# A change to a kernel

A Trainium2 kernel in Tile for eight cores. Each change is traced through the code before it is run; then its result is given, and at the end why.

## The inputs

From the reference program:

~~~python
D_MODEL = 2048
BATCH = 1
SEQ = 256
DEPTH = 2
N_META = 16
EPS = 1e-6
ATT_HEADS = 8
QK_NOPE = 128
QK_ROPE = 64
V_DIM = 128
Q_LORA = 512
KV_LORA = 256
ROPE_THETA = 10000.0
Q_BLOCK = 128
ATT_WIDTH = ATT_HEADS * V_DIM
SSM_GROUP = 16
SSM_WIDTH = D_MODEL - ATT_WIDTH
SSM_GROUPS = SSM_WIDTH // SSM_GROUP
SSM_STATE = 64
DT_MIN = 1e-3
DT_MAX = 1e-1
MIX_WIDTH = ATT_WIDTH + SSM_WIDTH
IN_COLS = Q_LORA + KV_LORA + QK_ROPE + SSM_WIDTH
D_FF = 5632
N_EXPERTS = 8
TOP_K = 2
D_FF_EXPERT = 1408
N_DENSE = (DEPTH + 1) // 2
N_MOE = DEPTH // 2
kernel_name = "hybrid_mla_s5_moe_encoder"
F32 = jnp.float32
~~~

The reference program's inputs, by name, type and shape, before any split over the cores:

~~~text
x: bfloat16 [1, 256, 2048]
meta_tokens: bfloat16 [16, 2048]
mix_norm: bfloat16 [2, 2048]
w_in: bfloat16 [2, 2048, 1856]
q_norm: bfloat16 [2, 512]
w_uq: bfloat16 [2, 512, 1536]
kv_norm: bfloat16 [2, 256]
w_ukv: bfloat16 [2, 256, 2048]
ssm_lambda_re: bfloat16 [2, 2, 64, 64]
ssm_lambda_im: bfloat16 [2, 2, 64, 64]
ssm_log_step: bfloat16 [2, 2, 64]
ssm_b_re: bfloat16 [2, 2, 64, 64, 16]
ssm_b_im: bfloat16 [2, 2, 64, 64, 16]
ssm_c_re: bfloat16 [2, 2, 64, 16, 64]
ssm_c_im: bfloat16 [2, 2, 64, 16, 64]
ssm_d: bfloat16 [2, 1024]
ssm_w_glu: bfloat16 [2, 1024, 1024]
attn_out_norm: bfloat16 [2, 1024]
ssm_out_norm: bfloat16 [2, 1024]
w_out: bfloat16 [2, 2048, 2048]
ffn_norm: bfloat16 [2, 2048]
dense_w_gate: bfloat16 [1, 2048, 5632]
dense_w_up: bfloat16 [1, 2048, 5632]
dense_w_down: bfloat16 [1, 5632, 2048]
moe_router: bfloat16 [1, 2048, 8]
moe_w_gate: bfloat16 [1, 8, 2048, 1408]
moe_w_up: bfloat16 [1, 8, 2048, 1408]
moe_w_down: bfloat16 [1, 8, 1408, 2048]
final_norm: bfloat16 [2048]
~~~

## The kernel

This version passes the check below. Parts that the changes do not touch are left out, as marked.

~~~python
import math
import numpy as np
from concourse import mybir
import concourse.bass as bass
F16 = mybir.dt.float16
BF = mybir.dt.bfloat16
F32 = mybir.dt.float32
U16 = mybir.dt.uint16
ALU = mybir.AluOpType
AF = mybir.ActivationFunctionType
AX = mybir.AxisListType
L = 272
META = 16
EPS = 1e-6
G8 = [list(range(8))]
R1, R2, R3, S, P = 0, 45056, 90112, 114688, 136960
MAGIC = 12582912.0
TWO_PI = 6.283185
def input_shard_spec():
    c8 = ("core_a", "core_b", "hbm")
    return {
        "w_uq": (None, None, c8),
# ... lines 23 to 43 left out
def _rope_consts():
    inv = 10000.0 ** (-np.arange(0, 64, 2, dtype=np.float64) / 64)
    ang = inv[:, None] * np.arange(L, dtype=np.float64)[None, :]
    c, s = np.cos(ang), np.sin(ang)
    cs = np.concatenate([c, c, s, s], 0)
    cd = np.concatenate([c, c, c, c], 0)
    sd = np.concatenate([s, s, s, s], 0)
    return cs, cd, sd
def kernel(tc, ins, outs):
    nc = tc.nc
    out = outs[0]
    V, A, PE, GP, SP = nc.vector, nc.scalar, nc.tensor, nc.gpsimd, nc.sync
# ... lines 56 to 62 left out
    NT = np.stack([nE, nE, nF, nF]).reshape(1, -1).repeat(128, 0)
    NM = np.stack([nE, nF]).reshape(1, -1).repeat(128, 0)
# ... lines 65 to 70 left out
    c4 = np.concatenate([(kk_[:, None] < kk_[None, :]).astype(np.float16), np.ones((128, 128), np.float16), np.tile(kk_[None, :].astype(np.float16), (128, 1))], 1)
# ... lines 72 to 75 left out
    rows = np.arange(832)
# ... lines 77 to 85 left out
        for dup in range(2):
            sel[40 + j, dup * 64 + j] = 1
    for j in range(32):
        for dup in range(2):
# ... lines 90 to 92 left out
    with tc.manual_schedule(engines={mybir.EngineType.SP, mybir.EngineType.PE, mybir.EngineType.DVE, mybir.EngineType.Activation, mybir.EngineType.Pool}), tc.sbuf_pool(name="main", bufs=1) as pool, tc.psum_pool(name="ps", bufs=8) as pp:
        cnt = [0]
        def T(off, shape, dt, name):
            cnt[0] += 1
            return pool.tile(list(shape), dt, offset=off, name=f"{name}_{cnt[0]}", tag=f"{name}_{cnt[0]}")
        def PS():
            cnt[0] += 1
            return pp.tile([128, 512], F32, name="ps", tag="ps")
        def mm(o, l, r, st, sp):
            PE.matmul(o, lhsT=l, rhs=r, start=st, stop=sp)
        def warm(n):
            if not n:
                return
            wps = PS()
            for _ in range(n):
                mm(wps[:, :], I16[:], I16[:].unsqueeze(1).to_broadcast([128, 4, 128]), True, True)
        def xchg(dst, src, repeat=None, rearrange=None):
            with tc.collective(replica_groups=G8, shared_outs=[dst], sems=1) as cc:
                (recv,) = cc.sems
                inc = cc.remote_dma_broadcast_einops(dst.bitcast(U16), src.bitcast(U16), remote_sem=recv, repeat=repeat, rearrange=rearrange)
                cc.wait_inc(recv, inc, acquire=[dst])
        gdump = nc.dram_tensor("gdump", [16, 4], F16, kind="Internal")
        gcnt = [0]
        def gate(t):
            g = gcnt[0]
            gcnt[0] += 1
            SP.dma_start(out=gdump[g:g + 1, 0:2], in_=t)
        pof = [P + 57184]
        def small(shape, dt, name):
            n = int(np.prod(shape[1:])) * (4 if dt == F32 else 2)
            t = T(pof[0], shape, dt, name)
            pof[0] += (n + 31) // 32 * 32
            assert pof[0] <= 196608 - 512
            return t
# ... lines 127 to 129 left out
        lamt = T(R3 + 14336, [32, 2, 2, 64], BF, "lamt")
        ldt = small([128, 32], BF, "ldt")
        gm0 = small([128, 16], F32, "gm0")
        gb = T(R3 + 23680, [16, 128], BF, "gb")
        XS = R2 + 28672
# ... lines 135 to 138 left out
        SP.dma_start(out=xt[2][0:16, :], in_=ins["x"][0, 240:256, :])
        xq = T(R3 + 23040, [128, 256], BF, "xq")
        SP.dma_start(out=xq[:], in_=ins["x"][0, 240:256, :].rearrange("t (c f) -> (t c) f", c=8))
        A.dma_start(out=C2[:], in_=d_c2[:, :])
        A.dma_start(out=gb[:], in_=ins["mix_norm"][0].rearrange("(k p) -> k p", p=128))
        for i, nm in enumerate(("ssm_lambda_re", "ssm_lambda_im")):
            for dup in range(2):
                A.dma_start(out=lamt[:, i, dup, :], in_=ins[nm].rearrange("l d g p -> (l d g) p"))
        A.dma_start(out=ldt[:], in_=ins["ssm_log_step"].rearrange("l d g -> (l d g)").unsqueeze(0).to_broadcast([128, 32]))
        PH = C2[:, 0:4]
        NT4 = C2[:, 4:68].rearrange("p (tj d) -> p tj d", d=2)
        NM2 = C2[:, 68:100].rearrange("p (tj d) -> p tj d", d=2)
        RJ = C2[:, 100:135]
        SGN = C2[:, 135:136]
        HPI = C2[:, 136:137]
        MHALF = C2[:, 137:145]
        ident = C1[:, 0:128]
        CS = C1[:, 128:400]
        C3 = T(P + 1600, [128, 544], F32, "c3")
        COSD, SIND = C3[:, 0:272], C3[:, 272:544]
# ... lines 159 to 162 left out
        IBF = T(P + 4544, [128, 128], BF, "ibf")
        V.tensor_copy(IBF[:], ident)
        V.tensor_copy(I16[:], ident)
        H = T(P + 4800, [128, 2, L], F32, "h")
        smw = {}
        def load_win(l, part):
            w = smw.setdefault(l, {})
            if part == 0:
                w["win"] = T(S, [128, 16, 232], BF, "win")
            wi = ins["w_in"][l].rearrange("(k p) f -> p k f", p=128)
            for h in range(2):
                ks = slice(8 * h, 8 * h + 8)
                if part == 0:
                    SP.dma_start(out=w["win"][:, ks, 0:104], in_=wi[:, ks, bass.ds(pid * 104, 104)])
                else:
                    SP.dma_start(out=w["win"][:, ks, 104:232], in_=wi[:, ks, bass.ds(pid * 128 + 832, 128)])
# ... lines 179 to 191 left out
        def load_glu(l):
            w = smw[l]
            w["wglu"] = T(S + 15616, [128, 8, 128], BF, "wglu")
            SP.dma_start(out=w["wglu"][:], in_=ins["ssm_w_glu"][l].rearrange("(k p) f -> p k f", p=128))
            w["wout"] = T(S + 7424, [128, 16, 256], BF, "wout")
            for h in range(4):
                SP.dma_start(out=w["wout"][:, 4 * h:4 * h + 4, :], in_=ins["w_out"][l, 512 * h:512 * h + 512].rearrange("(k p) f -> p k f", p=128))
        rawt = [None] * 4
        def load_raw(i):
            nm = ("ssm_b_re", "ssm_b_im", "ssm_c_re", "ssm_c_im")[i]
            off = P + 36832 + 4096 * i if i < 2 else R3 + 14848 + 4096 * (i - 2)
            if i < 2:
                t = T(off, [32, 2, 1024], BF, "raw")
                for dup in range(2):
                    SP.dma_start(out=t[:, dup, :], in_=ins[nm].rearrange("l d g a b -> (l d g) (a b)"))
            else:
                t = T(off, [32, 16, 2, 64], BF, "raw")
                for dup in range(2):
                    SP.dma_start(out=t[:, :, dup, :], in_=ins[nm].rearrange("l d g a b -> (l d g) a b"))
            rawt[i] = t
        gsc = nc.dram_tensor("gsc", [2, 832], BF, kind="Internal")
# ... lines 213 to 224 left out
        def load_w0(k0, k1):
            for k in range(k0, k1):
                ksl = slice(128 * k, 128 * k + 128)
                SP.dma_start(out=W0[k // 8][:, k % 8, 0:704], in_=ins["dense_w_gate"][0, ksl, :])
                SP.dma_start(out=W0[k // 8][:, k % 8, 768:1408], in_=ins["dense_w_up"][0, ksl, 0:640])
        def load_w0_tail():
            for h in range(2):
                SP.dma_start(out=W0[h][:, :, 704:768], in_=ins["dense_w_up"][0, 1024 * h:1024 * h + 1024, 640:704].rearrange("(k p) f -> p k f", p=128))
# ... lines 233 to 236 left out
        mkb = small([128, 2], BF, "mkb")
        dtT = small([16, 2, 8], BF, "dtT")
        def load_prm():
            for l in range(2):
                SP.dma_start(out=prm_b[0:104, l, 0:1], in_=gsc[l, bass.ds(pid * 104, 104)].unsqueeze(1))
        def load_prm2():
            for l in range(2):
                SP.dma_start(out=prm_b[:, l, 1:2], in_=ins["attn_out_norm"][l].unsqueeze(1))
                SP.dma_start(out=prm_b[:, l, 2:3], in_=ins["ssm_out_norm"][l].unsqueeze(1))
                SP.dma_start(out=prm_b[:, l, 3:5], in_=ins["ffn_norm"][l].rearrange("(k p) -> p k", p=128))
                SP.dma_start(out=prm_b[:, l, 5:7], in_=ins["mix_norm"][l, bass.ds(pid * 256, 256)].rearrange("(k p) -> p k", p=128))
                SP.dma_start(out=dtT[:, l, :], in_=ins["ssm_d"][l].rearrange("(g c) -> c g", c=16))
# ... lines 249 to 262 left out
        def load_rest0():
            SP.dma_start(out=xo[0][0:16, :], in_=ins["meta_tokens"][:, bass.ds(pid * 256, 256)])
            SP.dma_start(out=xo[0][16:128, :], in_=ins["x"][0, 0:112, bass.ds(pid * 256, 256)])
            SP.dma_start(out=xo[1][:, :], in_=ins["x"][0, 112:240, bass.ds(pid * 256, 256)])
            SP.dma_start(out=xo[2][0:16, :], in_=ins["x"][0, 240:256, bass.ds(pid * 256, 256)])
            load_glu(0)
            SP.dma_start(out=wr[:], in_=ins["moe_router"][0, bass.ds(pid * 256, 256), :].rearrange("(k p) e -> p k e", p=128))
            SP.dma_start(out=e8[:], in_=d_e8[bass.ds(pid * 128, 128), :])
            load_prm2()
            load_w0(4, 16)
            load_w0_tail()
        lamT = small([128, 2, 32], F32, "lamT")
        RAW = T(R2 + 24576, [128, 4, 16, 32], F16, "RAW")
        dtv = small([128, 32], F32, "dtv")
        def ssm_lam():
            ps = PS()
            for i in range(2):
                mm(ps[:, 32 * i:32 * i + 32], lamt[:, i].rearrange("r a b -> r (a b)"), IBF[0:32, 0:32], True, True)
            mm(ps[:, 64:80], gb[:], IBF[0:16, 0:16], True, True)
            V.tensor_copy(lamT[:].rearrange("p a b -> p (a b)"), ps[:, 0:64])
            V.tensor_copy(gm0[:], ps[:, 64:80])
            A.activation(out=dtv[:], in_=ldt[:], func=AF.Exp)
        def ssm_raw(i):
            ps = PS()
            for c in range(16):
                if i < 2:
                    src = rawt[i][:].rearrange("r u (p c) -> r c (u p)", c=16)[:, c, :]
                else:
                    src = rawt[i][:, c].rearrange("r u p -> r (u p)")
                mm(ps[:, 32 * c:32 * c + 32], src, IBF[0:32, 0:32], True, True)
            A.copy(RAW[:, i].rearrange("p c r -> p (c r)"), ps[:])
        def build_ssm(l, B0, B):
            sl = slice(16 * l, 16 * l + 16)
            n = [0]
            def sm():
                n[0] += 64
                assert n[0] <= 1536
                return T(B0 + n[0] - 64, [128, 16], F32, "bs")
            def tt(o, a, b, op):
                V.tensor_tensor(out=o, in0=a, in1=b, op=op)
            def fl2(t):
                return t.rearrange("p a b -> p (a b)")
            ZA = B0 + 1536
# ... lines 306 to 310 left out
            def nfrac(o, a, t):
                V.tensor_scalar(out=t, in0=a, scalar1=MAGIC, scalar2=None, op0=ALU.add)
                V.scalar_tensor_tensor(out=o, in0=t, scalar=MAGIC, in1=a, op0=ALU.subtract, op1=ALU.subtract)
# ... lines 314 to 343 left out
            COS = T(P + 15776, [128, 16, 35], F32, "COS")
            SIN = T(P + 18016, [128, 16, 35], F32, "SIN")
            D0 = T(P + 20256, [128, 16, 35], F32, "D0")
            rcy = COS
            RE = GP if l else V
# ... lines 349 to 364 left out
            SE = GP
            def st(o, a, b, op):
                SE.tensor_tensor(out=o, in0=a, in1=b, op=op)
# ... lines 368 to 393 left out
            def pterm(o, ta, xa):
                tt(o, tT[:, ta].unsqueeze(2).to_broadcast(sh), xa.unsqueeze(1).to_broadcast(sh), ALU.mult)
            EG = T(ZA, [128, 8, 16, 16], F16, "EG")
            tmpb = T(ZA + 4096, [128, 8, 16, 16], F16, "tmpb")
            ET = T(P + 22496, [128, 16, 128], F16, "ET")
            Fm = T(P + 26592, [128, 8, 16, 16], F16, "Fm")
            F2 = T(P + 30688, [128, 128, 16], F16, "F2")
            M = T(P + 34784, [128, 8, 128], F16, "M")
# ... lines 402 to 426 left out
            KC = T(ZA, [128, 8, 240], F16, "KC")
# ... lines 428 to 448 left out
            for s in range(8 if l else 0):
                SP.dma_start(out=M[16 * s:16 * s + 16, :, :], in_=KC[0:16, :, (7 - s) * 16:(7 - s) * 16 + 128])
            yield
            for q in range(4):
                ps = PS()
                mm(ps[0:64, :], I16[:, 64:128], Fl[:, 512 * q:512 * q + 512], True, True)
                mm(ps[64:128, :], I16[:, 0:64], Fl[:, 512 * q:512 * q + 512], True, True)
                A.copy(F2l[:, 512 * q:512 * q + 512], ps[:])
            if l == 0:
                for q in range(4):
                    ps = PS()
                    for s in range(8):
                        mm(ps[:, 0:256].rearrange("p (j c) -> p j c", j=2), Z16[:, 112 - 16 * s:240 - 16 * s], KC[:, 2 * q:2 * q + 2, (7 - s) * 16:(7 - s) * 16 + 128], s == 0, s == 7)
                    A.copy(fl2(M[:, 2 * q:2 * q + 2]), ps[:, 0:256])
            B.update(F=Ff, F2=F2)
            yield
        def rs_tok(ms_src, n, name):
            r = T(misc(n * 4), [128, n], F32, name)
            V.tensor_scalar(out=r[:], in0=ms_src, scalar1=EPS, scalar2=None, op0=ALU.add)
            GP.tensor_tensor(out=r[:], in0=r[:], in1=MHALF[:, 0:n], op=ALU.pow)
            return r
        mof = [0]
        def misc(nbytes):
            nb = (nbytes + 31) // 32 * 32
            if mof[0] + nb > 1024:
                mof[0] = 0
            o = P + 50688 + mof[0]
            mof[0] += nb
            return o
        def rows_of(dst, cols, tts, doff, scale=None):
            diag = T(doff, [128, len(tts), 128], F32, "diag")
            V.tensor_tensor(out=diag[:], in0=ident.unsqueeze(1).to_broadcast([128, len(tts), 128]), in1=cols.unsqueeze(2).to_broadcast([128, len(tts), 128]), op=ALU.mult)
            ps = PS()
            w = tts[-1][1] - tts[0][0]
            for j, (a, b) in enumerate(tts):
                a0 = a - tts[0][0]
                mm(ps[:, a0:a0 + b - a], ones[0:b - a, :], diag[0:b - a, j, 0:b - a], True, True)
            A.copy(dst, ps[:, 0:w])
            return ps
        def part_ss(sqs, col, tts, base):
            ps = PS()
            for j, (a, b) in enumerate(tts):
                for i, s in enumerate(sqs):
                    mm(ps[0:b - a, j:j + 1], s[:, a - base:b - base], col, i == 0, i == len(sqs) - 1)
            return ps
        T0 = [(0, 128), (128, 256), (256, 272)]
        T1 = [(16, 144), (144, 272)]
        warm(8)
        ssm_lam()
        warm(4)
        B = {}
        bgen = build_ssm(0, R3, B)
        next(bgen)
        XT = T(P + 6976, [128, 16, L], BF, "xt0")
        win0 = smw[0]["win"]
        wg32 = T(R2 + 12288, [128, 16, 104], F32, "wg32")
        whi = T(R2 + 5312, [128, 16, 104], F16, "whi")
        wlo = T(R2 + 8640, [128, 16, 104], F16, "wlo")
        wu0 = T(R2 + 40960, [128, 16, 128], F16, "wu0")
        def xtr(k0, k1):
            for k in range(k0, k1):
                ps = PS()
                for j, (a, b) in enumerate(T0):
                    mm(ps[:, a:b], xt[j][0:b - a, 128 * k:128 * k + 128], IBF[0:b - a, 0:b - a], True, True)
                if k % 2 == 0:
                    V.tensor_copy(XT[:, k, :], ps[:, 0:L])
                else:
                    A.copy(XT[:, k, :], ps[:, 0:L])
# ... lines 517 to 521 left out
        def ssq(j):
            a, b = T0[j]
            if j == 2:
                A.activation(out=junk[:, 0:256], in_=xq[:], func=AF.Square, scale=2048.0 ** -0.5, accum_out=sq8[:])
                return
            A.activation(out=junk[0:b - a, :], in_=xt[j][0:b - a, :], func=AF.Square, scale=2048.0 ** -0.5, accum_out=ss0[0:b - a, j:j + 1])
        def wfold(h):
            ks = slice(8 * h, 8 * h + 8)
            gbc = lambda n: gm0[:, ks].unsqueeze(2).to_broadcast([128, 8, n])
            GP.tensor_tensor(out=wg32[:, ks], in0=win0[:, ks, 0:104], in1=gbc(104), op=ALU.mult)
            A.copy(whi[:, ks], wg32[:, ks])
        def ufold(h):
            ks = slice(8 * h, 8 * h + 8)
            gbc = lambda n: gm0[:, ks].unsqueeze(2).to_broadcast([128, 8, n])
            GP.tensor_tensor(out=wu0[:, ks], in0=win0[:, ks, 104:232], in1=gbc(128), op=ALU.mult)
        def wfold2(h):
            ks = slice(8 * h, 8 * h + 8)
            V.tensor_tensor(out=wlo[:, ks], in0=wg32[:, ks], in1=whi[:, ks], op=ALU.subtract)
        ssq(0)
        ssq(1)
        ssq(2)
        V.tensor_reduce(out=sel8[:], in_=ident.rearrange("p (t c) -> p t c", c=8), axis=AX.X, op=ALU.add)
        xtr(0, 16)
        mC0 = T(P + 51712, [128, 2 * L + 12], F16, "mC")
        GP.memset(mC0[:], 0.0)
        wfold(0)
        wfold(1)
        ps = PS()
        mm(ps[0:16, 0:1], sel8[:], sq8[:], True, True)
        V.tensor_copy(ss0[0:16, 2:3], ps[0:16, 0:1])
        rh0t = rs_tok(ss0[:], 3, "rh0")
        wfold2(0)
        wfold2(1)
        ufold(0)
        ufold(1)
        def prep0():
            V.tensor_copy(mkb[0:104, :], mkf[0:104, :])
            V.tensor_copy(prm[:, :, 0:1], prm_b[:, :, 0:1])
        def own_h():
            for m in range(2):
                ps = PS()
                for j, (a, b) in enumerate(T0):
                    mm(ps[:, a:b], xo[j][0:b - a, 128 * m:128 * m + 128], IBF[0:b - a, 0:b - a], True, True)
                A.copy(H[:, m, :], ps[:, 0:L])
        def send_A(l, gcol, q0, tts, hsq):
            w = L - q0
            n3 = len(tts)
            mA = T(P + 56064, [128, 2 * w + 2 * n3], F16, "mA")
            if n3 == 3:
                GP.memset(mA[:, 2 * w:], 0.0)
            for g in range(2):
                V.tensor_scalar(out=mA[:, g * w:(g + 1) * w], in0=H[:, g, q0:L], scalar1=prm[:, l, gcol + g:gcol + g + 1], scalar2=None, op0=ALU.mult)
            A.activation(out=hsq[:], in_=H[:, :, q0:L], func=AF.Square)
            ps = part_ss([hsq[:, 0], hsq[:, 1]], onec[:, 0:1], tts, q0)
            mv = mA[:, 2 * w:].bitcast(F32)
            for j, (a, b) in enumerate(tts):
                V.tensor_copy(mv[0:b - a, j:j + 1], ps[0:b - a, j:j + 1])
            XG = T(P + 6976, [128, 8, 2 * w + 2 * n3], F16, "XG")
            xchg(XG[:], mA[:], repeat="R p f -> S p R f")
            warm(10)
            ms = T(misc(12), [128, n3], F32, "msA")
            V.tensor_reduce(out=ms[:], in_=XG[:, :, 2 * w:].bitcast(F32).rearrange("p r c -> p c r"), axis=AX.X, op=ALU.add)
            r = rs_tok(ms[:], n3, "rA")
            return XG, r
        def mixer(l, get_x, rh, B, TA, W, loads, hooks):
            hk = lambda nm: hooks.get(nm, lambda: None)()
            q0 = 0 if l == 0 else META
            nq = L - q0
            tq = T0 if l == 0 else T1
            n3 = len(tq)
            XO = P + 6976
            nh = 1 if l else 2
            CW = nh * L
            psc, psu = PS(), PS()
            cws = [lambda k: W["win"][:, k, 0:104]] if l else [lambda k: whi[:, k, :], lambda k: wlo[:, k, :]]
            uw = (lambda k: W["win"][:, k, 104:232]) if l else (lambda k: wu0[:, k, :])
            Rh = T(TA + 14752, [128, L], F32, "Rh") if l else T(TA + 22272, [128, L], F32, "Rh")
            for k in range(16):
                mm(psc[0:104, 0:L], cws[0](k), get_x(k), k == 0, l == 1 and k == 15)
            rows_of(Rh[:], rh(), T0, TA + 19104)
            hk("rows")
            for cw in cws[1:]:
                for k in range(16):
                    mm(psc[0:104, 0:L], cw(k), get_x(k), False, k == 15)
            for k in range(8):
                mm(psu[:, 0:L], uw(k), get_x(k), k == 0, False)
            if l:
                mC = T(P + 51712, [128, CW + 12], F16, "mC")
                GP.memset(mC[:], 0.0)
            else:
                mC = mC0
            c32 = T(TA + 13120, [128, L], F32, "c32")
            V.tensor_tensor(out=c32[0:104, :], in0=psc[0:104, 0:L], in1=Rh[0:104, :], op=ALU.mult)
            sq = T(TA + 14208, [128, L], BF, "sqc")
            A.activation(out=sq[0:104, :], in_=c32[0:104, :], func=AF.Square)
            if l:
                V.tensor_scalar(out=mC[0:104, 0:L], in0=c32[0:104, :], scalar1=prm[0:104, l, 0:1], scalar2=None, op0=ALU.mult)
            else:
                cg = T(TA + 20640, [128, L], F32, "cg")
                V.tensor_scalar(out=cg[0:104, :], in0=c32[0:104, :], scalar1=prm[0:104, l, 0:1], scalar2=None, op0=ALU.mult)
                V.tensor_copy(mC[0:104, 0:L], cg[0:104, :])
                V.tensor_tensor(out=mC[0:104, L:2 * L], in0=cg[0:104, :], in1=mC[0:104, 0:L], op=ALU.subtract)
            ps = PS()
            for j, (a, b) in enumerate(T0):
                mm(ps[0:b - a, j:j + 1], sq[0:104, a:b], mkb[0:104, 1:2], True, True)
            for j, (a, b) in enumerate(tq):
                mm(ps[0:b - a, 3 + j:4 + j], sq[0:104, a:b], mkb[0:104, 0:1], True, True)
            mv = mC[:, CW:].bitcast(F32)
            V.tensor_copy(mv[:, 0:2], ps[:, 0:2])
            V.tensor_copy(mv[:, 3:5], ps[:, 3:5])
            V.tensor_copy(mv[0:16, 2:3], ps[0:16, 2:3])
            if len(tq) == 3:
                V.tensor_copy(mv[0:16, 5:6], ps[0:16, 5:6])
            CG = T(P + 36832, [128, 8, L + 12], F16, "CG") if l else T(R2 + 28672, [128, 8, CW + 12], F16, "CG")
            xchg(CG[:], mC[:], repeat="R p f -> S p R f")
            loads(0, CG[0:1, 0, 0:2])
            for k in range(8, 16):
                mm(psu[:, 0:L], uw(k), get_x(k), False, k == 15)
            hk("postC")
            def ssm():
                u16 = T(TA, [128, L], F16, "u16")
                V.tensor_tensor(out=u16[:], in0=psu[:, 0:L], in1=Rh[:], op=ALU.mult)
                ut = T(TA + 544, [34, 8, 8, 16], F16, "ut")
# ... lines 645 to 654 left out
                U = T(TA + 2592, [128, 8, 34], F16, "U")
# ... lines 656 to 704 left out
                y = psy[:, q0:L]
                w1 = T(TA + 3136, [128, nq], F32, "w1")
                w2 = T(TA + 4224, [128, nq], F32, "w2")
                g2 = T(TA + 12032, [128, nq], F32, "g2")
                A.activation(out=w1[:], in_=y, func=AF.Square)
                V.tensor_scalar(out=w1[:], in0=w1[:], scalar1=0.044715, scalar2=1.0, op0=ALU.mult, op1=ALU.add)
                V.tensor_tensor(out=w1[:], in0=w1[:], in1=y, op=ALU.mult)
                A.activation(out=w2[:], in_=w1[:], func=AF.Tanh, scale=math.sqrt(2.0 / math.pi))
                V.scalar_tensor_tensor(out=g2[:], in0=w2[:], scalar=1.0, in1=y, op0=ALU.add, op1=ALU.mult)
                mG = T(P + 52288, [128, nq], F16, "mG")
                A.activation(out=mG[:], in_=g2[:], func=AF.Copy, scale=0.5)
                GG = T(P + 41376, [128, 8, nq], F16, "GG")
                xchg(GG[:], mG[:], repeat="R p f -> S p R f")
                loads(1, GG[0:1, 0, 0:2])
                yield (g2, GG)
            def att():
                V.tensor_scalar(out=W["wq"][:, :, 192:224], in0=W["wq"][:, :, 160:192], scalar1=-1.0, scalar2=None, op0=ALU.mult)
# ... lines 722 to 769 left out
                PT = T(XO + 6752, [128, 3, nq], F16, "PT")
# ... lines 771 to 792 left out
                for i, (ka, kb) in enumerate(T0):
                    if i == 1:
                        V.tensor_copy(PT[0:kb - ka, i, :], pst[i][0:kb - ka, 0:nq])
                    else:
                        A.copy(PT[0:kb - ka, i, :], pst[i][0:kb - ka, 0:nq])
                pso = PS()
                for i, (ka, kb) in enumerate(T0):
                    mm(pso[:, 0:nq], Vv[0:kb - ka, i, :], PT[0:kb - ka, i, :], i == 0, i == 2)
                mO = T(P + 53408, [128, nq + 2 * n3], F16, "mO")
                GP.memset(mO[:, nq:], 0.0)
                sq2 = T(TA + 21728, [128, nq], BF, "sq2")
                A.activation(out=sq2[:], in_=pso[:, 0:nq], func=AF.Square)
                V.tensor_scalar(out=mO[:, 0:nq], in0=pso[:, 0:nq], scalar1=prm[:, l, 1:2], scalar2=None, op0=ALU.mult)
                ps = part_ss([sq2[:]], onec[:, 1:2], tq, q0)
                mv = mO[:, nq:].bitcast(F32)
                for j, (a, b) in enumerate(tq):
                    V.tensor_copy(mv[0:b - a, j:j + 1], ps[0:b - a, j:j + 1])
                OG = T(P + 36832, [128, 8, nq + 2 * n3], F16, "OG")
                xchg(OG[:], mO[:], repeat="R p f -> S p R f")
                yield OG
            gs, ga = ssm(), att()
            next(gs)
            hk("postU")
            next(ga)
            hk("att0")
            next(ga)
            hk("att0b")
            next(ga)
            next(gs)
            next(ga)
            next(ga)
            hk("att1")
            g2, GG = next(gs)
            next(ga)
            OG = next(ga)
            def glu():
                psg = PS()
                for k in range(8):
                    mm(psg[:, 0:nq], W["wglu"][:, k, :], GG[:, k, :], k == 0, k == 7)
                th = T(TA + 22272, [128, nq], F32, "th")
                A.activation(out=th[:], in_=psg[:, 0:nq], func=AF.Tanh, scale=0.5)
                V.scalar_tensor_tensor(out=g2[:], in0=th[:], scalar=1.0, in1=g2[:], op0=ALU.add, op1=ALU.mult)
                mS = T(P + 52832, [128, nq + 2 * n3], F16, "mS")
                GP.memset(mS[:, nq:], 0.0)
                sq3 = T(TA + 14208, [128, nq], BF, "sq3")
                A.activation(out=sq3[:], in_=g2[:], func=AF.Square, scale=0.25)
                V.tensor_scalar(out=mS[:, 0:nq], in0=g2[:], scalar1=prm[:, l, 2:3], scalar2=0.25, op0=ALU.mult, op1=ALU.mult)
                ps = part_ss([sq3[:]], onec[:, 1:2], tq, q0)
                mv = mS[:, nq:].bitcast(F32)
                for j, (a, b) in enumerate(tq):
                    V.tensor_copy(mv[0:b - a, j:j + 1], ps[0:b - a, j:j + 1])
                SG = T(P + 45728, [128, 8, nq + 2 * n3], F16, "SG")
                xchg(SG[:], mS[:], repeat="R p f -> S p R f")
                warm(6)
                return SG
            SG = glu()
            def omm(pw, buf, kb0, m):
                for k in range(8):
                    mm(pw[m][:, 0:nq], W["wout"][:, kb0 + k, 128 * m:128 * m + 128], buf[:, k, 0:nq], k == 0, k == 7)
            def orow(buf, ro):
                ms = T(misc(12), [128, n3], F32, "ms")
                V.tensor_reduce(out=ms[:], in_=buf[:, :, nq:].bitcast(F32).rearrange("p r c -> p c r"), axis=AX.X, op=ALU.add)
                r = rs_tok(ms[:], n3, "rs")
                R = T(ro, [128, nq], F32, "R")
                rows_of(R[:], r[:], tq, TA + 19104)
                return R
            def oadd(pw, R, m):
                t = T(TA + 3136 + 1088 * m, [128, nq], F32, "wo")
                V.tensor_tensor(out=t[:], in0=pw[m][:, 0:nq], in1=R[:], op=ALU.mult)
                V.tensor_tensor(out=H[:, m, q0:L], in0=H[:, m, q0:L], in1=t[:], op=ALU.add)
            po, pz = [PS(), PS()], [PS(), PS()]
            omm(po, OG, 0, 0)
            omm(po, OG, 0, 1)
            RO = orow(OG, TA + 16928)
            oadd(po, RO, 0)
            oadd(po, RO, 1)
            omm(pz, SG, 8, 0)
            omm(pz, SG, 8, 1)
            RS = orow(SG, TA + 18016)
            oadd(pz, RS, 0)
            oadd(pz, RS, 1)
        def glu_hid(pg, pu, R, R05, n, hid_out, i, base, rows=128):
            a = T(base, [128, n], F32, "ga")
            b = T(base + 1088, [128, n], F32, "gb")
            t = T(base + 2176 + 1088 * (i % 2), [128, n], F32, "gt")
            V.tensor_tensor(out=a[0:rows], in0=pg, in1=R[0:rows], op=ALU.mult)
            V.tensor_tensor(out=b[0:rows], in0=pu, in1=R05[0:rows], op=ALU.mult)
            A.activation(out=t[0:rows], in_=a[0:rows], func=AF.Tanh, scale=0.5)
            V.scalar_tensor_tensor(out=t[0:rows], in0=t[0:rows], scalar=1.0, in1=a[0:rows], op0=ALU.add, op1=ALU.mult)
            V.tensor_tensor(out=hid_out, in0=t[0:rows], in1=b[0:rows], op=ALU.mult)
        def loads0(step, t):
            if step == 0:
                gate(t)
                load_rest0()
        def rows0():
            prep0()
            next(bgen)
        def postC0():
            next(bgen)
            next(bgen)
        def postU0():
            for i in range(4):
                ssm_raw(i)
        def nx():
            next(bgen)
        def nx2():
            next(bgen)
            next(bgen)
            warm(6)
            next(bgen)
        def att1():
            for _ in bgen:
                pass
            A.activation(out=sq8[:], in_=sq8[:], func=AF.Exp)
            V.tensor_copy(prm[:, :, 1:8], prm_b[:, :, 1:8])
            own_h()
        mixer(0, lambda k: XT[:, k, :], lambda: rh0t[:], B, R2, smw[0], loads0, {"rows": rows0, "postC": postC0, "postU": postU0, "att0": nx2, "att0b": nx, "att1": att1})
        hsq = T(R2 + 23360, [128, 2, L], BF, "hsq")
        XG, rA = send_A(0, 3, 0, T0, hsq)
        gate(XG[0:1, 0, 0:2])
        DD = T(R3, [128, 6, 2048], BF, "DD")
# ... lines 914 to 922 left out
        MG = [T(R2 + 22528 * i, [128, 8, 1408], BF, "MG") for i in range(2)]
        MU = [T(R1 + 22528 * i, [128, 8, 1408], BF, "MU") for i in range(2)]
        def load_moe(t, nm, k0, k1):
            for k in range(k0, k1):
                SP.dma_start(out=t[k // 8][:, k % 8, :], in_=ins[nm][0, 0, 128 * k:128 * k + 128, :])
        B1 = {}
        bgen = build_ssm(1, R2 + 28672, B1)
        RF = T(P + 49024, [128, L], F32, "RF")
        rows_of(RF[:], rA[:], T0, R2 + 19104)
        load_moe(MG, "moe_w_gate", 0, 8)
        hid = T(P + 45728, [128, 6, L], F16, "hid0")
        GP.memset(hid[64:128, 5, :], 0.0)
        next(bgen)
        next(bgen)
        wsel = lambda k: (W0[k // 8], k % 8)
        xk = lambda k: XG[:, k // 2, (k % 2) * L:(k % 2 + 1) * L]
        for f in range(5):
            pg, pu = PS(), PS()
            for o, w in ((pg, 0), (pu, 768)):
                for k in range(16):
                    t, kk = wsel(k)
                    mm(o[:, 0:L], t[:, kk, w + 128 * f:w + 128 * f + 128], xk(k), k == 0, k == 15)
            glu_hid(pg[:, 0:L], pu[:, 0:L], RF, RF, L, hid[:, f, :], f, P + 51712)
            next(bgen)
            if f == 1:
                next(bgen)
        pg = PS()
        for k in range(16):
# ... lines 951 to 972 left out
                mm(ps[:, 0:L], I16[:], dst[m][:, r, :], r == 0, r == 7)
            V.tensor_tensor(out=H[:, m, :], in0=H[:, m, :], in1=ps[:, 0:L], op=ALU.add)
        NQ = 256
        hsq = T(R3 + 23360, [128, 2, L], BF, "hsq")
        XG1, rA1 = send_A(1, 5, 0, T0, hsq)
        gate(XG1[0:1, 0, 0:2])
        load_moe(MG, "moe_w_gate", 12, 16)
        def loads1(step, t):
            gate(t)
            if step == 0:
                load_moe(MU, "moe_w_up", 0, 16)
# ... lines 984 to 989 left out
        V.tensor_tensor(out=wrg[:], in0=wr[:], in1=prm[:, 1, 3:5].unsqueeze(2).to_broadcast([128, 2, 8]), op=ALU.mult)
# ... lines 991 to 993 left out
        hsq = T(R3 + 23360, [128, 2, NQ], BF, "hsq")
        A.activation(out=hsq[:], in_=H[:, :, META:L], func=AF.Square)
# ... lines 996 to 1019 left out
        def Q(shape, dt, name):
            n = int(np.prod(shape[1:])) * (2 if dt in (F16, BF) else 4)
            t = T(qo[0], shape, dt, name)
            qo[0] += (n + 31) // 32 * 32
            assert qo[0] <= P + 28640
            return t
        lgm = Q([128, 2, 9], F32, "lgm")
        V.tensor_reduce(out=lgm[:].rearrange("p j c -> p (j c)"), in_=XT2[:, :, 512:548].bitcast(F32).rearrange("p r c -> p c r"), axis=AX.X, op=ALU.add)
        rr = rs_tok(lgm[:, :, 8], 2, "rr")
        lg = Q([128, 2, 8], F32, "lg")
        V.tensor_tensor(out=lg[:], in0=lgm[:, :, 0:8], in1=rr[:].unsqueeze(2).to_broadcast([128, 2, 8]), op=ALU.mult)
# ... lines 1031 to 1034 left out
        V.tensor_tensor(out=lo8[:], in0=lg[:], in1=e8[:].unsqueeze(1).to_broadcast([128, 2, 8]), op=ALU.mult)
        lo = Q([128, 2], F32, "lo")
        V.tensor_reduce(out=lo[:], in_=lo8[:], axis=AX.X, op=ALU.add)
        mask = Q([128, 2], F32, "mask")
        V.tensor_tensor(out=mask[:], in0=lo[:], in1=m8[:, :, 1], op=ALU.is_ge)
# ... lines 1040 to 1048 left out
        V.tensor_tensor(out=mr[:], in0=mask[:], in1=rr[:], op=ALU.mult)
        pos = Q([128, 4], F32, "pos")
        V.tensor_copy(pos[:, 0:3], psp[:, 0:3])
        ST = T(P + 19872, [128, 2, 128], F16, "ST")
        SG_ = T(P + 20896, [128, 2, 128], F16, "SGt")
        S2 = T(P + 20384, [128, 2, 128], F16, "S2")
        XA = T(P + 45728, [128, 16, 128], F16, "XA")
        hid = T(P + 24576, [128, 11, 128], F16, "hid1")
        Y = T(P + 15776, [128, 2048], F16, "Y")
# ... lines 1058 to 1064 left out
        V.tensor_tensor(out=ga[:, :, 0], in0=m8[:, :, 1], in1=m8[:, :, 0], op=ALU.subtract)
        V.tensor_tensor(out=ga[:, :, 1], in0=lo[:], in1=m8[:, :, 0], op=ALU.subtract)
        A.activation(out=ga[:], in_=ga[:], func=AF.Exp)
        go = Q([128, 2], F32, "go")
        V.tensor_scalar(out=go[:], in0=ga[:, :, 0], scalar1=2.0, scalar2=2.0, op0=ALU.mult, op1=ALU.add)
        V.reciprocal(out=go[:], in_=go[:])
        V.tensor_tensor(out=go[:], in0=go[:], in1=ga[:, :, 1], op=ALU.mult)
        V.tensor_tensor(out=go[:], in0=go[:], in1=mask[:], op=ALU.mult)
        def moe_gather():
            for q in range(4):
                ps = PS()
                for i in range(4):
                    k = 4 * q + i
                    for j in range(2):
                        mm(ps[:, 128 * i:128 * i + 128], XT2[:, k // 2, 256 * j + 128 * (k % 2):256 * j + 128 * (k % 2) + 128], ST[:, j, :], j == 0, j == 1)
                o = XA[:, 4 * q:4 * q + 4, :].rearrange("p a b -> p (a b)")
                if q % 2 == 0:
                    V.tensor_copy(o, ps[:])
                else:
                    A.copy(o, ps[:])
        def moe_s2():
            for j in range(2):
                V.tensor_scalar(out=SG_[:, j, :], in0=IOTA, scalar1=pos[:, j:j + 1], scalar2=go[:, j:j + 1], op0=ALU.is_equal, op1=ALU.mult)
            ps = PS()
            for j in range(2):
                mm(ps[:, 128 * j:128 * j + 128], SG_[:, j, :], I16[:], True, True)
            A.copy(S2[:].rearrange("p j t -> p (j t)"), ps[:, 0:256])
# ... lines 1092 to 1144 left out
        V.tensor_tensor(out=hf[:], in0=pf[:].rearrange("p (m t) -> p m t", m=16), in1=gf[:].unsqueeze(2).to_broadcast([128, 16, 32]), op=ALU.mult)
        sqf = T(P + 17984, [128, 16, 32], BF, "sqf")
        A.activation(out=sqf[:].rearrange("p m t -> p (m t)"), in_=pf[:], func=AF.Square)
# ... lines 1148 to 1151 left out
        pso = PS()
# ... lines 1153 to 1159 left out
        V.tensor_scalar(out=mF[:], in0=pso[:], scalar1=rf[:, 0:1], scalar2=None, op0=ALU.mult)
        FG = T(P + 6976, [128, 8, 512], BF, "FG")
# ... lines 1162 to 1166 left out
~~~

## The check

Each version is built for the chip and then run in the instruction-level simulator with its race detector on. The run must end, and the outputs must be finite and agree with the reference within bounds. A version can fail by a data race, a semaphore race, a deadlock, NaN or inf, wrong values, a read of memory that it has not written, or a refusal by the build. The simulator fills memory that was never written with NaN and refuses most reads of bytes that still belong to an earlier tile. Tile gives a tile its slot at its first write; tiles of one tag take their slots in the order in which the code first writes them, while other ready work may be reordered; a deadlock over slots is found when the kernel is built. The race detector takes semaphore waits and drains, with what follows from them, as order. Queue order serves between TensorE's matmuls and transposes, except in the row-tile case below; on another engine it does not order a compute instruction's write after an earlier compute instruction's read, whatever the distance. It also counts as data races, when nothing orders them, two engines on one PSUM bank and 32-partition quadrant, reads included; two matmuls from different row tiles of one tiling mode into one bank and quadrant; and two Pool instructions in which different Q7 cores both read or both write the same 16 partitions, the cores being counted from each operand's start partition. A wait on an engine's compute instruction covers its earlier compute instructions. Most reads of SBUF or PSUM bytes last written under another tensor's name are refused, padding included.

## Change 1, to the kernel above

~~~diff
--- before.py
+++ after.py
@@ -139,12 +139,11 @@
         SP.dma_start(out=xt[2][0:16, :], in_=ins["x"][0, 240:256, :])
         xq = T(R3 + 23040, [128, 256], BF, "xq")
         SP.dma_start(out=xq[:], in_=ins["x"][0, 240:256, :].rearrange("t (c f) -> (t c) f", c=8))
+        for i, nm in enumerate(("ssm_lambda_re", "ssm_lambda_im")):
+            A.dma_start(out=lamt[:, i, 0, :], in_=ins[nm].rearrange("l d g p -> (l d g) p"))
+        A.dma_start(out=ldt[:], in_=ins["ssm_log_step"].rearrange("l d g -> (l d g)").unsqueeze(0).to_broadcast([128, 32]))
         A.dma_start(out=C2[:], in_=d_c2[:, :])
         A.dma_start(out=gb[:], in_=ins["mix_norm"][0].rearrange("(k p) -> k p", p=128))
-        for i, nm in enumerate(("ssm_lambda_re", "ssm_lambda_im")):
-            for dup in range(2):
-                A.dma_start(out=lamt[:, i, dup, :], in_=ins[nm].rearrange("l d g p -> (l d g) p"))
-        A.dma_start(out=ldt[:], in_=ins["ssm_log_step"].rearrange("l d g -> (l d g)").unsqueeze(0).to_broadcast([128, 32]))
         PH = C2[:, 0:4]
         NT4 = C2[:, 4:68].rearrange("p (tj d) -> p tj d", d=2)
         NM2 = C2[:, 68:100].rearrange("p (tj d) -> p tj d", d=2)
@@ -276,11 +275,10 @@
         dtv = small([128, 32], F32, "dtv")
         def ssm_lam():
             ps = PS()
+            V.tensor_copy(lamt[:, :, 1, :], lamt[:, :, 0, :])
             for i in range(2):
                 mm(ps[:, 32 * i:32 * i + 32], lamt[:, i].rearrange("r a b -> r (a b)"), IBF[0:32, 0:32], True, True)
-            mm(ps[:, 64:80], gb[:], IBF[0:16, 0:16], True, True)
             V.tensor_copy(lamT[:].rearrange("p a b -> p (a b)"), ps[:, 0:64])
-            V.tensor_copy(gm0[:], ps[:, 64:80])
             A.activation(out=dtv[:], in_=ldt[:], func=AF.Exp)
         def ssm_raw(i):
             ps = PS()
@@ -454,6 +452,7 @@
                 mm(ps[0:64, :], I16[:, 64:128], Fl[:, 512 * q:512 * q + 512], True, True)
                 mm(ps[64:128, :], I16[:, 0:64], Fl[:, 512 * q:512 * q + 512], True, True)
                 A.copy(F2l[:, 512 * q:512 * q + 512], ps[:])
+            yield
             if l == 0:
                 for q in range(4):
                     ps = PS()
@@ -489,13 +488,13 @@
             ps = PS()
             for j, (a, b) in enumerate(tts):
                 for i, s in enumerate(sqs):
-                    mm(ps[0:b - a, j:j + 1], s[:, a - base:b - base], col, i == 0, i == len(sqs) - 1)
+                    mm(ps[:, j:j + 1], s[:, a - base:a - base + 128], col, i == 0, i == len(sqs) - 1)
             return ps
         T0 = [(0, 128), (128, 256), (256, 272)]
         T1 = [(16, 144), (144, 272)]
         warm(8)
         ssm_lam()
-        warm(4)
+        warm(5)
         B = {}
         bgen = build_ssm(0, R3, B)
         next(bgen)
@@ -541,6 +540,9 @@
         ssq(1)
         ssq(2)
         V.tensor_reduce(out=sel8[:], in_=ident.rearrange("p (t c) -> p t c", c=8), axis=AX.X, op=ALU.add)
+        ps = PS()
+        mm(ps[:, 0:16], gb[:], IBF[0:16, 0:16], True, True)
+        V.tensor_copy(gm0[:], ps[:, 0:16])
         xtr(0, 16)
         mC0 = T(P + 51712, [128, 2 * L + 12], F16, "mC")
         GP.memset(mC0[:], 0.0)
@@ -549,6 +551,7 @@
         ps = PS()
         mm(ps[0:16, 0:1], sel8[:], sq8[:], True, True)
         V.tensor_copy(ss0[0:16, 2:3], ps[0:16, 0:1])
+        warm(4)
         rh0t = rs_tok(ss0[:], 3, "rh0")
         wfold2(0)
         wfold2(1)
@@ -568,14 +571,13 @@
             n3 = len(tts)
             mA = T(P + 56064, [128, 2 * w + 2 * n3], F16, "mA")
             if n3 == 3:
-                GP.memset(mA[:, 2 * w:], 0.0)
+                GP.memset(hsq[:, :, L:384], 0.0)
             for g in range(2):
                 V.tensor_scalar(out=mA[:, g * w:(g + 1) * w], in0=H[:, g, q0:L], scalar1=prm[:, l, gcol + g:gcol + g + 1], scalar2=None, op0=ALU.mult)
-            A.activation(out=hsq[:], in_=H[:, :, q0:L], func=AF.Square)
+            A.activation(out=hsq[:, :, 0:w], in_=H[:, :, q0:L], func=AF.Square)
             ps = part_ss([hsq[:, 0], hsq[:, 1]], onec[:, 0:1], tts, q0)
             mv = mA[:, 2 * w:].bitcast(F32)
-            for j, (a, b) in enumerate(tts):
-                V.tensor_copy(mv[0:b - a, j:j + 1], ps[0:b - a, j:j + 1])
+            V.tensor_copy(mv, ps[:, 0:n3])
             XG = T(P + 6976, [128, 8, 2 * w + 2 * n3], F16, "XG")
             xchg(XG[:], mA[:], repeat="R p f -> S p R f")
             warm(10)
@@ -595,7 +597,7 @@
             psc, psu = PS(), PS()
             cws = [lambda k: W["win"][:, k, 0:104]] if l else [lambda k: whi[:, k, :], lambda k: wlo[:, k, :]]
             uw = (lambda k: W["win"][:, k, 104:232]) if l else (lambda k: wu0[:, k, :])
-            Rh = T(TA + 14752, [128, L], F32, "Rh") if l else T(TA + 22272, [128, L], F32, "Rh")
+            Rh = T(TA + 22272, [128, L], F32, "Rh")
             for k in range(16):
                 mm(psc[0:104, 0:L], cws[0](k), get_x(k), k == 0, l == 1 and k == 15)
             rows_of(Rh[:], rh(), T0, TA + 19104)
@@ -605,6 +607,8 @@
                     mm(psc[0:104, 0:L], cw(k), get_x(k), False, k == 15)
             for k in range(8):
                 mm(psu[:, 0:L], uw(k), get_x(k), k == 0, False)
+            sq = T(TA + 14208, [128, 384], BF, "sqc")
+            GP.memset(sq[:, L:], 0.0)
             if l:
                 mC = T(P + 51712, [128, CW + 12], F16, "mC")
                 GP.memset(mC[:], 0.0)
@@ -612,8 +616,7 @@
                 mC = mC0
             c32 = T(TA + 13120, [128, L], F32, "c32")
             V.tensor_tensor(out=c32[0:104, :], in0=psc[0:104, 0:L], in1=Rh[0:104, :], op=ALU.mult)
-            sq = T(TA + 14208, [128, L], BF, "sqc")
-            A.activation(out=sq[0:104, :], in_=c32[0:104, :], func=AF.Square)
+            A.activation(out=sq[0:104, 0:L], in_=c32[0:104, :], func=AF.Square)
             if l:
                 V.tensor_scalar(out=mC[0:104, 0:L], in0=c32[0:104, :], scalar1=prm[0:104, l, 0:1], scalar2=None, op0=ALU.mult)
             else:
@@ -623,15 +626,11 @@
                 V.tensor_tensor(out=mC[0:104, L:2 * L], in0=cg[0:104, :], in1=mC[0:104, 0:L], op=ALU.subtract)
             ps = PS()
             for j, (a, b) in enumerate(T0):
-                mm(ps[0:b - a, j:j + 1], sq[0:104, a:b], mkb[0:104, 1:2], True, True)
+                mm(ps[:, j:j + 1], sq[0:104, a:a + 128], mkb[0:104, 1:2], True, True)
             for j, (a, b) in enumerate(tq):
-                mm(ps[0:b - a, 3 + j:4 + j], sq[0:104, a:b], mkb[0:104, 0:1], True, True)
+                mm(ps[:, 3 + j:4 + j], sq[0:104, a:a + 128], mkb[0:104, 0:1], True, True)
             mv = mC[:, CW:].bitcast(F32)
-            V.tensor_copy(mv[:, 0:2], ps[:, 0:2])
-            V.tensor_copy(mv[:, 3:5], ps[:, 3:5])
-            V.tensor_copy(mv[0:16, 2:3], ps[0:16, 2:3])
-            if len(tq) == 3:
-                V.tensor_copy(mv[0:16, 5:6], ps[0:16, 5:6])
+            V.tensor_copy(mv[:, 0:3 + n3], ps[:, 0:3 + n3])
             CG = T(P + 36832, [128, 8, L + 12], F16, "CG") if l else T(R2 + 28672, [128, 8, CW + 12], F16, "CG")
             xchg(CG[:], mC[:], repeat="R p f -> S p R f")
             loads(0, CG[0:1, 0, 0:2])
@@ -710,9 +709,9 @@
                 V.tensor_scalar(out=w1[:], in0=w1[:], scalar1=0.044715, scalar2=1.0, op0=ALU.mult, op1=ALU.add)
                 V.tensor_tensor(out=w1[:], in0=w1[:], in1=y, op=ALU.mult)
                 A.activation(out=w2[:], in_=w1[:], func=AF.Tanh, scale=math.sqrt(2.0 / math.pi))
+                mG = T(P + 52288, [128, nq], F16, "mG")
+                V.scalar_tensor_tensor(out=mG[:], in0=w2[:], scalar=1.0, in1=y, op0=ALU.add, op1=ALU.mult)
                 V.scalar_tensor_tensor(out=g2[:], in0=w2[:], scalar=1.0, in1=y, op0=ALU.add, op1=ALU.mult)
-                mG = T(P + 52288, [128, nq], F16, "mG")
-                A.activation(out=mG[:], in_=g2[:], func=AF.Copy, scale=0.5)
                 GG = T(P + 41376, [128, 8, nq], F16, "GG")
                 xchg(GG[:], mG[:], repeat="R p f -> S p R f")
                 loads(1, GG[0:1, 0, 0:2])
@@ -799,14 +798,14 @@
                 for i, (ka, kb) in enumerate(T0):
                     mm(pso[:, 0:nq], Vv[0:kb - ka, i, :], PT[0:kb - ka, i, :], i == 0, i == 2)
                 mO = T(P + 53408, [128, nq + 2 * n3], F16, "mO")
-                GP.memset(mO[:, nq:], 0.0)
-                sq2 = T(TA + 21728, [128, nq], BF, "sq2")
-                A.activation(out=sq2[:], in_=pso[:, 0:nq], func=AF.Square)
+                sq2 = T(TA + 21728, [128, 384], BF, "sq2")
+                if n3 == 3:
+                    GP.memset(sq2[:, nq:], 0.0)
+                A.activation(out=sq2[:, 0:nq], in_=pso[:, 0:nq], func=AF.Square)
                 V.tensor_scalar(out=mO[:, 0:nq], in0=pso[:, 0:nq], scalar1=prm[:, l, 1:2], scalar2=None, op0=ALU.mult)
                 ps = part_ss([sq2[:]], onec[:, 1:2], tq, q0)
                 mv = mO[:, nq:].bitcast(F32)
-                for j, (a, b) in enumerate(tq):
-                    V.tensor_copy(mv[0:b - a, j:j + 1], ps[0:b - a, j:j + 1])
+                V.tensor_copy(mv, ps[:, 0:n3])
                 OG = T(P + 36832, [128, 8, nq + 2 * n3], F16, "OG")
                 xchg(OG[:], mO[:], repeat="R p f -> S p R f")
                 yield OG
@@ -819,7 +818,9 @@
             hk("att0b")
             next(ga)
             next(gs)
+            hk("rot")
             next(ga)
+            hk("att1b")
             next(ga)
             hk("att1")
             g2, GG = next(gs)
@@ -830,45 +831,48 @@
                 for k in range(8):
                     mm(psg[:, 0:nq], W["wglu"][:, k, :], GG[:, k, :], k == 0, k == 7)
                 th = T(TA + 22272, [128, nq], F32, "th")
-                A.activation(out=th[:], in_=psg[:, 0:nq], func=AF.Tanh, scale=0.5)
+                A.activation(out=th[:], in_=psg[:, 0:nq], func=AF.Tanh, scale=0.25)
                 V.scalar_tensor_tensor(out=g2[:], in0=th[:], scalar=1.0, in1=g2[:], op0=ALU.add, op1=ALU.mult)
                 mS = T(P + 52832, [128, nq + 2 * n3], F16, "mS")
-                GP.memset(mS[:, nq:], 0.0)
-                sq3 = T(TA + 14208, [128, nq], BF, "sq3")
-                A.activation(out=sq3[:], in_=g2[:], func=AF.Square, scale=0.25)
+                sq3 = T(TA + 14208, [128, 384], BF, "sq3")
+                if n3 == 3:
+                    GP.memset(sq3[:, nq:], 0.0)
+                A.activation(out=sq3[:, 0:nq], in_=g2[:], func=AF.Square, scale=0.25)
                 V.tensor_scalar(out=mS[:, 0:nq], in0=g2[:], scalar1=prm[:, l, 2:3], scalar2=0.25, op0=ALU.mult, op1=ALU.mult)
                 ps = part_ss([sq3[:]], onec[:, 1:2], tq, q0)
                 mv = mS[:, nq:].bitcast(F32)
-                for j, (a, b) in enumerate(tq):
-                    V.tensor_copy(mv[0:b - a, j:j + 1], ps[0:b - a, j:j + 1])
+                V.tensor_copy(mv, ps[:, 0:n3])
                 SG = T(P + 45728, [128, 8, nq + 2 * n3], F16, "SG")
                 xchg(SG[:], mS[:], repeat="R p f -> S p R f")
-                warm(6)
                 return SG
             SG = glu()
             def omm(pw, buf, kb0, m):
                 for k in range(8):
                     mm(pw[m][:, 0:nq], W["wout"][:, kb0 + k, 128 * m:128 * m + 128], buf[:, k, 0:nq], k == 0, k == 7)
-            def orow(buf, ro):
-                ms = T(misc(12), [128, n3], F32, "ms")
-                V.tensor_reduce(out=ms[:], in_=buf[:, :, nq:].bitcast(F32).rearrange("p r c -> p c r"), axis=AX.X, op=ALU.add)
-                r = rs_tok(ms[:], n3, "rs")
-                R = T(ro, [128, nq], F32, "R")
-                rows_of(R[:], r[:], tq, TA + 19104)
-                return R
             def oadd(pw, R, m):
                 t = T(TA + 3136 + 1088 * m, [128, nq], F32, "wo")
                 V.tensor_tensor(out=t[:], in0=pw[m][:, 0:nq], in1=R[:], op=ALU.mult)
                 V.tensor_tensor(out=H[:, m, q0:L], in0=H[:, m, q0:L], in1=t[:], op=ALU.add)
             po, pz = [PS(), PS()], [PS(), PS()]
+            def orow_r(buf):
+                ms = T(misc(12), [128, n3], F32, "ms")
+                V.tensor_reduce(out=ms[:], in_=buf[:, :, nq:].bitcast(F32).rearrange("p r c -> p c r"), axis=AX.X, op=ALU.add)
+                return rs_tok(ms[:], n3, "rs")
+            def orow_R(r, ro):
+                R = T(ro, [128, nq], F32, "R")
+                rows_of(R[:], r[:], tq, TA + 19104)
+                return R
+            rO = orow_r(OG)
             omm(po, OG, 0, 0)
             omm(po, OG, 0, 1)
-            RO = orow(OG, TA + 16928)
+            RO = orow_R(rO, TA + 16928)
+            warm(3)
             oadd(po, RO, 0)
-            oadd(po, RO, 1)
+            rS = orow_r(SG)
             omm(pz, SG, 8, 0)
             omm(pz, SG, 8, 1)
-            RS = orow(SG, TA + 18016)
+            oadd(po, RO, 1)
+            RS = orow_R(rS, TA + 18016)
             oadd(pz, RS, 0)
             oadd(pz, RS, 1)
         def glu_hid(pg, pu, R, R05, n, hid_out, i, base, rows=128):
@@ -895,6 +899,9 @@
                 ssm_raw(i)
         def nx():
             next(bgen)
+        def nxx():
+            next(bgen)
+            next(bgen)
         def nx2():
             next(bgen)
             next(bgen)
@@ -906,8 +913,8 @@
             A.activation(out=sq8[:], in_=sq8[:], func=AF.Exp)
             V.tensor_copy(prm[:, :, 1:8], prm_b[:, :, 1:8])
             own_h()
-        mixer(0, lambda k: XT[:, k, :], lambda: rh0t[:], B, R2, smw[0], loads0, {"rows": rows0, "postC": postC0, "postU": postU0, "att0": nx2, "att0b": nx, "att1": att1})
-        hsq = T(R2 + 23360, [128, 2, L], BF, "hsq")
+        mixer(0, lambda k: XT[:, k, :], lambda: rh0t[:], B, R2, smw[0], loads0, {"rows": rows0, "postC": postC0, "postU": postU0, "att0": nx2, "att0b": nx, "rot": nxx, "att1b": nx, "att1": att1})
+        hsq = T(R2 + 5312, [128, 2, 384], BF, "hsq")
         XG, rA = send_A(0, 3, 0, T0, hsq)
         gate(XG[0:1, 0, 0:2])
         DD = T(R3, [128, 6, 2048], BF, "DD")
@@ -928,7 +935,6 @@
         B1 = {}
         bgen = build_ssm(1, R2 + 28672, B1)
         RF = T(P + 49024, [128, L], F32, "RF")
-        rows_of(RF[:], rA[:], T0, R2 + 19104)
         load_moe(MG, "moe_w_gate", 0, 8)
         hid = T(P + 45728, [128, 6, L], F16, "hid0")
         GP.memset(hid[64:128, 5, :], 0.0)
@@ -942,6 +948,8 @@
                 for k in range(16):
                     t, kk = wsel(k)
                     mm(o[:, 0:L], t[:, kk, w + 128 * f:w + 128 * f + 128], xk(k), k == 0, k == 15)
+                if f == 0 and w == 0:
+                    rows_of(RF[:], rA[:], T0, P + 36832)
             glu_hid(pg[:, 0:L], pu[:, 0:L], RF, RF, L, hid[:, f, :], f, P + 51712)
             next(bgen)
             if f == 1:
@@ -973,7 +981,7 @@
                 mm(ps[:, 0:L], I16[:], dst[m][:, r, :], r == 0, r == 7)
             V.tensor_tensor(out=H[:, m, :], in0=H[:, m, :], in1=ps[:, 0:L], op=ALU.add)
         NQ = 256
-        hsq = T(R3 + 23360, [128, 2, L], BF, "hsq")
+        hsq = T(R3 + 5312, [128, 2, 384], BF, "hsq")
         XG1, rA1 = send_A(1, 5, 0, T0, hsq)
         gate(XG1[0:1, 0, 0:2])
         load_moe(MG, "moe_w_gate", 12, 16)
~~~

### Trace

1. Hunks in order.
 - Input DMAs: `lamt` loads only dup 0; `ldt` moves ahead of `C2`, `gb`.
 - `ssm_lam`: V copies dup 0 to dup 1; the `gm0` matmul leaves.
 - `build_ssm`: one more `yield`, after the F2 copies.
 - `part_ss`: 128 output rows for every block.
 - `warm` counts; the `gm0` matmul reappears before `xtr(0, 16)`.
 - `send_A`: zeroed `hsq` tail, one statistics copy.
 - `mixer`: `Rh` at TA+22272 for both layers; `sq` is 384 wide; `mv` is one copy.
 - `mG` on V without the 0.5; `th` scale 0.25.
 - `sq2`, `sq3` are 384 wide; memsets of `mO`, `mS` tails go.
 - Hooks `rot`, `att1b`; `orow` is split.
 - `hsq` at R2+5312 and R3+5312; `rows_of(RF)` goes inside the f loop, diag at P+36832.

2. `lamt`: who writes dup 1? `V.tensor_copy(lamt[:, :, 1, :], lamt[:, :, 0, :])` covers 32 partitions, both i, 64 columns, ahead of the matmuls that read 128 columns of `lamt[:, i]`. Both DMAs fill dup 0 first. These are tracked dependencies on one tile, so all bytes are defined.

3. `gm0`: is it read before it is written? The readers printed are `wfold` and `ufold`, called after `xtr(0, 16)`; the copy comes before. `gb` must survive `next(bgen)`. It holds R3+23680..23936. `xq` at R3+23040..23552 is likewise read after that `next`, by `ssq(2)`. Visible build tiles lie at R3..R3+1536 (`bs`) and ZA=R3+1536 upward (EG and tmpb end at R3+9728). Lines 306 to 364 are partly left out; nothing printed reaches 23680.

4. `part_ss` widths. T0 gives a=0, 128, 256, so the last slice is 256..384. `hsq` writes: `GP.memset(hsq[:, :, L:384], 0.0)` covers 272..383 and the activation 0..271. Column j=2 thus has rows 16..127 zero, as the old memset gave. With T1 and base 16, slices are 0..128 and 128..256, and nq=256, so `sq2` and `sq3` need no tail; `if n3 == 3` fits. In the mixer, `sq[0:104, a:a + 128]` with a=16, 144 ends at 272, with a=256 at 384; its tail is always memset.

5. Is every sent byte written once the memsets are gone? `mA` is 2w+2·3=550 fp16; data 544, then mv of 3 fp32, and `V.tensor_copy(mv, ps[:, 0:n3])` covers 128 rows × 3. `mO` and `mS`: nq+2·n3, again n3 fp32 over all rows. `mC`: with n3=3 columns 0..5; with n3=2 columns 0..4, and column 5 keeps the retained memset. Every PSUM column read was written over 128 rows by its matmul. Each group starts only after the previous one in that bank has finished; the Trainium skill (PSUM page) says the first flag clears bits, not data, so earlier columns stay.

6. Do the wider tiles overlap live data? `sq`: TA+14208..14976; `c32` ends at 14208. In layer 0 this lies inside `wg32` (R2+12288..18944), last read by `wfold2(1)`. In layer 1 the old `Rh` at TA+14752 would collide, but `Rh` now begins at 22272. `sq3` covers the same span after `att` has ended.

7. `sq2`: TA+21728 plus 768 gives 22496, which enters `Rh` (22272..23360) by 224 bytes. Is `Rh` read later? Its last printed read is the `u16` multiply, in the first `next(gs)`; `sq2` is written in the last `next(ga)`. Lines 656 to 704 are left out and show no further use. `th`, also at 22272, is first written in `glu()`, after the `part_ss` that reads `sq2`, which is never read again. The overlap is with dead bytes.

8. `Rh` in layer 1 ends at TA+23360. The call to `mixer(1, ...)` is left out, so TA is unseen. With R3 it would end at R3+23360, where the third `hsq` begins.

9. `hsq` moves: 2·384·2=1536 bytes, R2+5312..6848. This is inside the dead `whi` (ends 8640); `wo` tiles end at R2+5312. `load_moe` later overwrites it by DMA as MG, after its matmul reads by tracked dependency. At R3+5312 lies DD, whose use lies in the left-out lines before `send_A(1, ...)`.

10. `rows_of(RF[:], rA[:], T0, P + 36832)`: diag P+36832..38368. M ends at P+34784+2048=36832, so it touches but does not overlap. OG lies there and is finished with. `RF` (49024..50112) is written before `glu_hid` reads it. `rA` sits in the 1024-byte misc ring; no printed allocation intervenes. PSUM order is pg, rows tile, pu by first writes; pg's group has stopped. Three of eight slots are held, so no wait cycle is visible.

11. GLU arithmetic. Before, `mG`=g2/2 and tanh(0.5·z). Now `mG`=g2, the product is 2z, and tanh(0.25·2z) is the same. `g2` itself is unchanged. The V instruction has SBUF `w2` and a single PSUM input `y`, writing fp16 to SBUF, which is legal; `mG` 52288..52832 keeps its place.

12. Split `orow`: rO, then omm, RO, `oadd(po, RO, 0)`, then rS, whose reduce waits for SG. SG's exchange was issued in `glu()` before this, so V waits on nothing behind itself. Diag at TA+19104 is reused with tracked dependencies. PS tiles: po two, rows one, warm one, pz two, rows one, seven in all. The `misc` call count is the same.

13. Generator steps. Before `att1` the calls number 1+1+2+3+1=8, now plus `nxx` 2 and `nx` 1 = 11. Would a `next` run past the end? The last printed yields come after the M DMAs, after F2 and after `B.update`; the earlier ones are partly left out, so the total cannot be formed. `for _ in bgen` in `att1` still finishes layer 0. For layer 1 eight calls are printed; its finishing calls are unseen. The second `next(gs)` still follows exactly eight calls, and the new yield falls near the end, so what it needs can shift only if the eighth call had gone past it.

14. Moving the build steps between attention steps: build tiles P+15776..36832 and R3; attention's printed `PT` ends at P+6976+6752+1632=P+15360, the rest in TA=R2. These are disjoint. PSUM users in the build evacuate at once; how many banks `att` holds across its yields is not printed.

15. Pool: the added memsets all start at partition 0 and write disjoint columns of their tiles, so core mapping agrees. PSUM is not touched by GP.

16. Weighing: no printed line leads to a failure. The riskiest new access is the `sq2` tail over `Rh`, closed by `u16` being the last printed reader of `Rh`; next comes the yield count, which the printed lines cannot settle. The forecast is that the version passes, with residual risk in the generator count and unseen tiles.

Verdict before the run: it passes the check (chance of passing: 76 in 100).

### Result

The version passed the check.

## Why change 1 passed

A near version deadlocked:

~~~text
concourse.bass_interp.DeadlockException: Deadlock detected!
Tile x1_293_1437 (needed by I-1439, InstTensorTensor from kernel.py::365) is waiting for a slot of tag 'x1_293' (without tag= or offset=, a tile's tag is its name) of pool 'main' (bufs=1); live tiles on the bytes of that tag's free slots: mag_263_1291.
Tile diag_277_1341 (needed by I-1342, InstTensorTensor from kernel.py::479) is waiting for a slot of tag 'diag_277' (without tag= or offset=, a tile's tag is its name) of pool 'main' (bufs=1); live tiles on the bytes of that tag's free slots: MG_249_1258.
[cut]
~~~

From that version to this one:

~~~diff
--- before.py
+++ after.py
@@ -950,5 +950,5 @@
                     mm(o[:, 0:L], t[:, kk, w + 128 * f:w + 128 * f + 128], xk(k), k == 0, k == 15)
                 if f == 0 and w == 0:
-                    rows_of(RF[:], rA[:], T0, R2 + 19104)
+                    rows_of(RF[:], rA[:], T0, P + 36832)
             glu_hid(pg[:, 0:L], pu[:, 0:L], RF, RF, L, hid[:, f, :], f, P + 51712)
             next(bgen)
~~~

The place that could most easily have broken is the moved `rows_of(RF[:], rA[:], T0, ...)`. In the earlier passing kernel it stood before `load_moe(MG, "moe_w_gate", 0, 8)`, so its `diag` at R2+19104 took those bytes first and MG waited for their release. Change 1 puts the call inside the f loop, after that load.

`MG[0]` spans R2..R2+22528 and is already written. All of it is loaded early (k from 0 to 7), and its gate matmuls, in left-out lines, come later. A `diag` of 3·128·4 = 1536 bytes at R2+19104..20640 lies inside it.

The near version had that offset, as the diff shows, and its message reports the conflict: `diag_277_1341` waits on bytes where `MG_249_1258` is live. MG's release needs instructions after the dense loop, and that loop's `glu_hid` needs `RF`, which needs `diag`: a cycle. The companion line, `x1_293_1437` against `mag_263_1291`, is likely a consequence of instructions queued behind `diag`.

The line that prevents it is `rows_of(RF[:], rA[:], T0, P + 36832)`. P+36832..38368 starts where M ends, and the printed earlier users, `rawt` and OG, have had their last readers. The rule comes from the message and the stated slot rule: a tile gets its bytes only when the live tiles there are released.

On a chip. No chip run of this version is shown, and a pass in the simulator leaves that open.

The trace in hindsight. The forecast was right. Step 10 decided it: M ends at P+36832, `diag` runs to P+38368, and OG there is finished with. It closed the new place, but never noted that R2+19104 lies inside the already loaded `MG[0]`, and step 16 ranked `sq2` over `Rh` as the riskiest access instead. Step 14 is false in "the rest in TA=R2": the printed `mO` is at P+53408 and OG at P+36832, though both stay clear of the build tiles. The pass settles the doubts of steps 8, 9, 13 and 14 about the unseen second mixer call, DD, the generator count and the banks `att` holds, for the simulator. Steps 3, 7, 8, 9, 13 and 14 rested partly on left-out lines.

To carry over. When a scratch tile at a fixed offset is moved past a prefetch, check whether its bytes lie inside the prefetched tile and whether that tile's last reader depends on the scratch result.
